# A change to a kernel

A Trainium2 kernel in Tile. Each change is traced through the code before it is run; then its result is given, and at the end why.

## The inputs

From the reference program:

~~~python
D_MODEL = 1024
BATCH = 1
SEQ = 128
DEPTH = 2
DEC_BATCH = 1
DEC_SEQ = 1024
PAST_LEN = 128
GRID_W = 64
HEAD_DIM = 64
N_ATT_HEADS = 4
ATT_WIDTH = N_ATT_HEADS * 2 * HEAD_DIM
N_FOURIER_GROUPS = 4
FOURIER_GROUP_DIM = 64
FOURIER_WIDTH = N_FOURIER_GROUPS * FOURIER_GROUP_DIM
N_GMLP_HEADS = 4
GMLP_HEAD_DIM = 64
GMLP_WIDTH = N_GMLP_HEADS * GMLP_HEAD_DIM
CHUNK = 128
MIX_WIDTH = ATT_WIDTH + FOURIER_WIDTH + GMLP_WIDTH
IN_WIDTH = 4 * ATT_WIDTH + 2 * FOURIER_WIDTH + 3 * GMLP_WIDTH
ROPE_THETA = 10000.0
DEEPNORM_ALPHA = (2.0 * DEPTH) ** 0.25
DEEPNORM_BETA = (8.0 * DEPTH) ** -0.25
LN_EPS = 1e-5
RMS_EPS = 1e-5
BLOCK_Q = 128
kernel_name = 'hybrid_diffattn_fnet_gmlp_flow_step'
_drawn_inputs = setup_inputs
def setup_inputs(seed: int = 0) -> dict:
    key = jax.random.key(seed)
    ks = jax.random.split(key, 20)
    f32 = jnp.float32
    def nrm(k, shape, s):
        return jax.random.normal(k, shape, f32) * s
    return {
        'x_prompt': nrm(ks[0], (BATCH, SEQ, D_MODEL), 1.0),
        'x_sample': nrm(ks[1], (DEC_BATCH, DEC_SEQ, D_MODEL), 1.0),
        'c': nrm(ks[2], (DEC_BATCH, D_MODEL), 1.0),
        'cache_k': nrm(ks[3], (DEC_BATCH, DEPTH, N_ATT_HEADS, PAST_LEN, 2 * HEAD_DIM), 1.0),
        'cache_v': nrm(ks[4], (DEC_BATCH, DEPTH, N_ATT_HEADS, PAST_LEN, 2 * HEAD_DIM), 1.0),
        'c_ctx': nrm(ks[5], (D_MODEL,), 1.0),
        'w_ada': nrm(ks[6], (DEPTH, D_MODEL, 3 * D_MODEL), D_MODEL ** -0.5),
        'b_ada': nrm(ks[7], (DEPTH, 3 * D_MODEL), 0.02),
        'w_in': nrm(ks[8], (DEPTH, D_MODEL, IN_WIDTH), D_MODEL ** -0.5),
        'w_out': nrm(ks[9], (DEPTH, MIX_WIDTH, D_MODEL), DEEPNORM_BETA * MIX_WIDTH ** -0.5),
        'lam_q1': nrm(ks[10], (DEPTH, HEAD_DIM), 0.1),
        'lam_k1': nrm(ks[11], (DEPTH, HEAD_DIM), 0.1),
        'lam_q2': nrm(ks[12], (DEPTH, HEAD_DIM), 0.1),
        'lam_k2': nrm(ks[13], (DEPTH, HEAD_DIM), 0.1),
        'subln_w': 1.0 + nrm(ks[14], (DEPTH, 2 * HEAD_DIM), 0.02),
        'fourier_w': nrm(ks[15], (DEPTH, N_FOURIER_GROUPS, FOURIER_GROUP_DIM, FOURIER_GROUP_DIM), FOURIER_GROUP_DIM ** -0.5),
        'gmlp_ws': nrm(ks[16], (DEPTH, N_GMLP_HEADS, CHUNK, CHUNK), CHUNK ** -0.5),
        'gmlp_bs': nrm(ks[17], (DEPTH, N_GMLP_HEADS, CHUNK), 0.02),
        'ln_g': 1.0 + nrm(ks[18], (DEPTH, D_MODEL), 0.02),
        'ln_b': nrm(ks[19], (DEPTH, D_MODEL), 0.02),
    }
def setup_inputs(seed=0):
    import zlib
    import numpy as np
    out = dict(_drawn_inputs(seed))
    spreads = {}
    factors = {'cache_k': 6.319,
     'cache_v': 5.984,
     'lam_q1': 8.0,
     'lam_k1': 8.0,
     'lam_q2': 5.034,
     'lam_k2': 4.164,
     'subln_w': 8.0,
     'gmlp_bs': 8.0}
    for name, (base, spread) in spreads.items():
        noise = np.random.default_rng([zlib.crc32(name.encode()), seed]).standard_normal(out[name].shape)
        drawn = base * np.exp(spread * noise) if base else spread * noise
        out[name] = __import__('jax').numpy.asarray(drawn.astype(out[name].dtype))
    for name, factor in factors.items():
        out[name] = (out[name] * factor).astype(out[name].dtype)
    return out
~~~

## The kernel

This version passes the check below.

~~~python
import math
from contextlib import ExitStack
import numpy as np
import concourse.bass as bass
import concourse.tile as tile
from concourse import mybir
from concourse._compat import with_exitstack
F32 = mybir.dt.float32
F32R = mybir.dt.float32r
AF = mybir.ActivationFunctionType
ALU = mybir.AluOpType
AX = mybir.AxisListType
D = 1024
L = 2
H = 4
SEQ_S = 1024
SEQ_P = 128
NT = 9
TOK = 1152
CH = 384
KT = 8
ALPHA = (2.0 * L) ** 0.25
LN_EPS = 1e-5
RMS_EPS = 1e-5
LAM_INIT = [0.8 - 0.6 * math.exp(-0.3 * l) for l in range(L)]
SWAP = [k ^ 16 for k in range(32)]
U_Q, U_K, U_V, U_G, U_F, U_GF, U_U, U_VM, U_GM = 0, 4, 8, 12, 16, 18, 20, 22, 24
def f(ap):
    return ap.bitcast(F32)
@with_exitstack
def backbone_step(ctx, tc, xs, xp, cT, w_ada, b_ada, w_in, w_out, ckT, cv, lamv, sub, wf, wsT, bsT,
                  ln_g, ln_b, cst, rope, dft, y_s, y_p, new_k, new_v):
    nc = tc.nc
    pe, dve, act, pool, sp = nc.tensor, nc.vector, nc.scalar, nc.gpsimd, nc.sync
    cp = ctx.enter_context(tc.tile_pool(name="cp", bufs=1))
    hp = ctx.enter_context(tc.tile_pool(name="hp", bufs=1))
    wp = ctx.enter_context(tc.tile_pool(name="wp", bufs=3))
    bp = ctx.enter_context(tc.tile_pool(name="bp", bufs=1))
    st = ctx.enter_context(tc.tile_pool(name="st", bufs=4))
    ps = ctx.enter_context(tc.tile_pool(name="ps", bufs=1, space=bass.MemoryType.PSUM))
    dr = ctx.enter_context(tc.tile_pool(name="dr", bufs=1, space=bass.MemoryType.DRAM))
    act.preload_act_table_set("natural_log_exp_and_others")
    def psS():
        return ps.tile([128, 3, 512], F32, name="S", tag="S", bufs=1)
    def psM(shape=(128, 512), name="mm"):
        return ps.tile(list(shape), F32, name=name, tag="mm", bufs=2)
    def psT(shape=(128, 512), name="tr"):
        return ps.tile(list(shape), F32, name=name, tag="tr", bufs=2)
    def psV(shape=(128, 512), name="pv"):
        return ps.tile(list(shape), F32, name=name, tag="pv", bufs=1)
    def tW(shape, name="w", dt=F32R):
        return wp.tile(list(shape), dt, name=name, tag="W", bufs=3)
    def tX(shape, name="x", dt=F32):
        return wp.tile(list(shape), dt, name=name, tag="X", bufs=4)
    def tB(tag, shape, name, dt=F32R):
        return bp.tile(list(shape), dt, name=name, tag=tag, bufs={"K": 1, "V": 2}[tag])
    def tR(shape=(128, TOK), name="r", dt=F32):
        return bp.tile(list(shape), dt, name=name, tag="R", bufs=4)
    def tP(shape=(128, TOK), name="p", dt=F32):
        return bp.tile(list(shape), dt, name=name, tag="P", bufs=4)
    def tA(shape=(128, 2, 2, 256), name="a", dt=F32R):
        return bp.tile(list(shape), dt, name=name, tag="A", bufs=3)
    def small(shape, name, bufs=3, dt=F32):
        return st.tile(list(shape), dt, name=name, tag=name, bufs=bufs)
    cs = cp.tile([128, 768], F32, name="cs")
    sp.dma_start(cs, cst)
    ident, onesm = cs[:, 0:128], cs[:, 128:256]
    bdC, bdnS = cs[:, 256:384], cs[:, 384:512]
    dftp = cs[:, 512:768]
    rp = cp.tile([128, 2, SEQ_S], F32, name="rp")
    sel = cp.tile([2, 2, 128], F32, name="sel")
    epsr = cp.tile([128, 1], F32, name="epsr")
    halfn = cp.tile([128, 1], F32, name="halfn")
    dve.memset(epsr, RMS_EPS)
    dve.memset(halfn, -0.5)
    for cnd in range(2):
        dve.tensor_copy(sel[:, cnd, :], ident[0:2, cnd:cnd + 1].to_broadcast([2, 128]))
    csil = cp.tile([128, KT, 2], F32, name="csil")
    modT = [cp.tile([128, 2, KT, 2], F32, name=f"modT{l}") for l in range(L)]
    gate_d = dr.tile([L, 2, D], F32, name="gate_d")
    x1_d = [dr.tile([128, D], F32, name=f"x1_{t}") for t in range(NT)]
    mix_d = [dr.tile([128, NT, KT, 128], F32, name=f"mix_{l}") for l in range(L)]
    neglam = cp.tile([128, L], F32, name="neglam")
    subs = cp.tile([128, L], F32, name="subs")
    def silu_c():
        c_in = small([128, KT * 2], "c_in", 1)
        sp.dma_start(c_in, cT)
        e = small([128, KT * 2], "c_e", 1)
        act.activation(e, c_in, AF.Exp, scale=-1.0)
        act.activation(e, e, AF.Ln, bias=1.0)
        act.activation(e, e, AF.Exp, scale=-1.0)
        dve.tensor_tensor(csil.rearrange("p k c -> p (k c)"), c_in, e, op=ALU.mult)
    def small_consts():
        lt = tX([128, 512], "lamt")
        sp.dma_start(lt, lamv.partition_broadcast(128))
        pr = tX([128, 256], "lamp")
        dve.tensor_tensor(pr, lt[:, 0:256], lt[:, 256:512], op=ALU.mult)
        s = small([128, 4], "lams", 1)
        dve.tensor_reduce(s, pr.rearrange("p (a d) -> p a d", a=4), axis=AX.X, op=ALU.add)
        act.activation(s, s, AF.Exp)
        sb = small([128, L], "subi", 1)
        sp.dma_start(sb, sub)
        for l in range(L):
            dve.scalar_tensor_tensor(neglam[:, l:l + 1], s[:, L + l:L + l + 1], -LAM_INIT[l], s[:, l:l + 1],
                                     op0=ALU.add, op1=ALU.subtract)
            dve.tensor_scalar(subs[:, l:l + 1], sb[:, l:l + 1], 1.0 - LAM_INIT[l], None, op0=ALU.mult)
    def mods(l, part):
        ba = tX([2, D], "ba")
        sp.dma_start(ba, b_ada[l, part * D:(part + 1) * D].partition_broadcast(2))
        acc = [psM((2, 512), "macc") for _ in range(2)]
        for kt in range(KT):
            w = tX([128, D], "wada")
            sp.dma_start(w, w_ada[l, kt * 128:(kt + 1) * 128, part * D:(part + 1) * D])
            for n in range(2):
                pe.matmul(acc[n], lhsT=csil[:, kt, :], rhs=w[:, n * 512:(n + 1) * 512],
                          start=kt == 0, stop=kt == KT - 1)
        for n in range(2):
            dve.tensor_tensor(ba[:, n * 512:(n + 1) * 512], acc[n], ba[:, n * 512:(n + 1) * 512], op=ALU.add)
        if part == 2:
            sp.dma_start(gate_d[l], ba)
            return
        pt = psT((128, KT, 2), "modt")
        for kt in range(KT):
            pe.transpose(pt[:, kt, :], ba[:, kt * 128:(kt + 1) * 128], ident[0:2, 0:2])
        if part == 1:
            dve.tensor_scalar(modT[l][:, 1], pt, 1.0, None, op0=ALU.add)
        else:
            dve.tensor_copy(modT[l][:, 0], pt)
    def norm_stats(src):
        bs = small([128, 2, 6], "bns")
        for i in range(2):
            dve.bn_stats(bs[:, i], src[:, i * 512:(i + 1) * 512])
        mv = small([128, 2], "mv")
        dve.bn_aggr(mv, bs)
        rs = small([128, 2], "rs")
        dve.tensor_scalar(rs[:, 0:1], mv[:, 1:2], LN_EPS, None, op0=ALU.add)
        pool.tensor_tensor(rs[:, 1:2], rs[:, 0:1], halfn, op=ALU.pow)
        return mv[:, 0:1], rs[:, 1:2]
    def normalize(dst, src):
        mu, rstd = norm_stats(src)
        dve.tensor_scalar(dst, src, mu, rstd, op0=ALU.subtract, op1=ALU.mult)
    Hc = {}
    def new_h():
        for c in range(3):
            Hc[c] = hp.tile([128, 2, KT, CH], F32R, name=f"H{c}", tag=f"H{c}", bufs=1)
    def make_h(l, t, xn):
        cnd = 1 if t == 8 else 0
        c, o = t // 3, (t % 3) * 128
        h32 = tX([128, KT, 128], "h32")
        for half in range(2):
            pt = psT((128, 4, 128), "xt")
            for j in range(4):
                kt = half * 4 + j
                pe.transpose(pt[:, j, :], xn[:, kt * 128:(kt + 1) * 128], ident)
            for j in range(4):
                kt = half * 4 + j
                sc, sh = modT[l][:, 1, kt, cnd:cnd + 1], modT[l][:, 0, kt, cnd:cnd + 1]
                if half == 0:
                    act.activation(h32[:, kt], pt[:, j], AF.Identity, bias=sh, scale=sc)
                else:
                    dve.tensor_scalar(h32[:, kt], pt[:, j], sc, sh, op0=ALU.mult, op1=ALU.add)
        hi, lo = Hc[c][:, 0, :, o:o + 128], Hc[c][:, 1, :, o:o + 128]
        act.activation(hi, h32, AF.Copy)
        pool.tensor_tensor(lo, h32, f(hi), op=ALU.subtract)
    def load_unit(l, u, hi, lo):
        raw = tX([128, KT, 128], "wraw")
        sp.dma_start(raw, w_in[l, u].rearrange("p (k m) -> p k m", k=KT))
        act.activation(hi, raw, AF.Copy)
        pool.tensor_tensor(lo, raw, f(hi), op=ALU.subtract)
    def load_w128(l, u):
        w = tW([128, 2, KT, 128], "w128")
        load_unit(l, u, w[:, 0], w[:, 1])
        return w
    def load_w256(l, u):
        whi, wlo = tW([128, KT, 256], "whi"), tW([128, KT, 256], "wlo")
        for j in range(2):
            load_unit(l, u + j, whi[:, :, j * 128:(j + 1) * 128], wlo[:, :, j * 128:(j + 1) * 128])
        return whi, wlo
    def mm_dims(w, c):
        z = psM((128, CH), "z")
        n = 0
        for kt in range(KT):
            for a, b in ((0, 0), (0, 1), (1, 0)):
                pe.matmul(z, lhsT=w[:, a, kt, :], rhs=Hc[c][:, b, kt, :], start=n == 0, stop=n == 23)
                n += 1
        return z
    def mm_tok(whi, wlo, ts):
        z = psM((128, len(ts), 256), "zt")
        for i, t in enumerate(ts):
            c, o = t // 3, (t % 3) * 128
            n = 0
            for kt in range(KT):
                for a, b in ((0, 0), (0, 1), (1, 0)):
                    pe.matmul(z[:, i, :], lhsT=Hc[c][:, a, kt, o:o + 128],
                              rhs=(whi, wlo)[b][:, kt, :], start=n == 0, stop=n == 23)
                    n += 1
        return z
    def silu_to(dst, z, tmp):
        act.activation(tmp, z, AF.Exp, scale=-1.0)
        act.activation(tmp, tmp, AF.Ln, bias=1.0)
        act.activation(tmp, tmp, AF.Exp, scale=-1.0)
        dve.tensor_tensor(dst, z, tmp, op=ALU.mult)
    def rotate(w, scale, name):
        rt = tR(name=name)
        rpp = small([128, 128], name + "p", 2)
        for c in range(3):
            z = mm_dims(w, c)
            n = CH if c < 2 else 256
            zz = tX([128, CH], "zz")
            sh = tX([128, CH], "sh")
            act.activation(zz, z, AF.Copy, scale=scale)
            if c == 2:
                act.activation(rpp, zz[:, 256:384], AF.Copy)
            sl = slice(c * CH, c * CH + n)
            dve.stream_shuffle(sh[:, :n], zz[:, :n], mask=SWAP)
            pool.tensor_tensor(sh[:, :n], sh[:, :n], rp[:, 1, sl], op=ALU.mult)
            pool.tensor_tensor(zz[:, :n], zz[:, :n], rp[:, 0, sl], op=ALU.mult)
            dve.tensor_tensor(rt[:, sl], zz[:, :n], sh[:, :n], op=ALU.add)
        return rt, rpp
    def head_k(l, h):
        kr, kp = rotate(load_w128(l, U_K + h), 1.0, "kr")
        sp.dma_start(kr[:, SEQ_S:], ckT[l, h])
        sp.dma_start(new_k[l, h], kp)
        K = tB("K", [128, 2, TOK], "K")
        for m, a, b in ((0, 0, 64), (1, 64, 0)):
            act.activation(K[a:a + 64, m], kr[a:a + 64], AF.Copy)
            pool.tensor_tensor(K[b:b + 64, m], kr[a:a + 64], f(K[a:a + 64, m]), op=ALU.subtract)
        return K, kp
    def head_q(l, h):
        return rotate(load_w128(l, U_Q + h), 0.125, "qr")
    def head_v(l, h):
        w = load_w128(l, U_V + h)
        vT = tR(name="vT")
        for c in range(3):
            z = mm_dims(w, c)
            act.activation(vT[:, c * CH:(c + 1) * CH], z, AF.Copy)
        V = tB("V", [128, 2, NT, 128], "V")
        vp = small([128, 128], "vp", 2)
        vc = small([128, 128], "vc", 2)
        sp.dma_start(vc, cv[l, h])
        for g in range(2):
            pt = psT((128, 4, 128), "vt")
            for j in range(4):
                t = 4 * g + j
                pe.transpose(pt[:, j], vT[:, t * 128:(t + 1) * 128], ident)
            sl = slice(4 * g, 4 * g + 4)
            act.activation(V[:, 0, sl], pt, AF.Copy)
            dve.tensor_tensor(V[:, 1, sl], pt, f(V[:, 0, sl]), op=ALU.subtract)
        pt = psT((128, 128), "vtp")
        pe.transpose(pt, vT[:, SEQ_S:], ident)
        act.activation(vp, pt, AF.Copy)
        sp.dma_start(new_v[l, h], vp)
        act.activation(V[:, 0, 8], vc, AF.Copy)
        dve.tensor_tensor(V[:, 1, 8], vc, f(V[:, 0, 8]), op=ALU.subtract)
        return V, vp
    def head_g(l, h):
        w = load_w128(l, U_G + h)
        gs = tR(name="gs")
        for c in range(3):
            z = mm_dims(w, c)
            silu_to(gs[:, c * CH:(c + 1) * CH], z, tX([128, CH], "gt"))
        return gs
    def softmax_diff(l, p1, p2, zz, name):
        rz = small([128, 2], "rz")
        dve.reciprocal(rz, zz)
        pool.tensor_scalar(p2, p2, rz[:, 1:2], neglam[:, l:l + 1], op0=ALU.mult, op1=ALU.mult)
        dve.scalar_tensor_tensor(p1, p1, rz[:, 0:1], p2, op0=ALU.mult, op1=ALU.add)
    def finish_o(l, o, ms, n, gs, sl):
        sq = tX([128, 256], "sq")
        act.activation(sq[:, :n], o, AF.Square)
        pe.matmul(ms, lhsT=onesm, rhs=sq[:, :n], start=True, stop=True)
        dve.scalar_tensor_tensor(gs[:, sl], o, subs[:, l:l + 1], gs[:, sl], op0=ALU.mult, op1=ALU.mult)
        act.activation(sq[:, :n], ms, AF.Ln, bias=epsr)
        act.activation(sq[:, :n], sq[:, :n], AF.Exp, scale=-0.5)
        pool.tensor_tensor(gs[:, sl], gs[:, sl], sq[:, :n], op=ALU.mult)
    def attention(l, h, K, kp, qr, qp, V, vp, gs):
        for p in range(4):
            qs = slice(p * 256, (p + 1) * 256)
            Q = tX([128, 3, 256], "Q", F32R)
            act.activation(Q[0:64, 0], qr[0:64, qs], AF.Copy)
            act.activation(Q[64:128, 0], qr[0:64, qs], AF.Copy)
            act.activation(Q[64:128, 1], qr[64:128, qs], AF.Copy)
            act.activation(Q[0:64, 1], qr[64:128, qs], AF.Copy)
            pool.tensor_tensor(Q[0:64, 2], qr[0:64, qs], f(Q[0:64, 0]), op=ALU.subtract)
            pool.tensor_tensor(Q[64:128, 2], qr[64:128, qs], f(Q[64:128, 1]), op=ALU.subtract)
            aa = []
            for i in range(2):
                zz = small([128, 2], "zz2", 4)
                pm = []
                ql = slice(i * 128, (i + 1) * 128)
                for m in range(2):
                    S = psS()
                    r = slice(64 * m, 64 * m + 64)
                    for n in range(3):
                        pe.matmul(S[:, n, :CH], lhsT=Q[:, m, ql], rhs=K[:, m, n * CH:(n + 1) * CH],
                                  start=True, stop=False)
                        pe.matmul(S[:, n, :CH], lhsT=Q[r, 2, ql], rhs=K[r, m, n * CH:(n + 1) * CH],
                                  start=False, stop=True)
                    nm = small([128, 1], "nm", 4)
                    dve.tensor_reduce(nm, S[:, :, :CH], axis=AX.XY, op=ALU.max, negate=True)
                    P = tP(name="P")
                    act.activation(P.rearrange("p (c k) -> p c k", c=3), S[:, :, :CH], AF.Exp, bias=nm,
                                   accum_out=zz[:, m:m + 1])
                    pm.append(P)
                softmax_diff(l, pm[0], pm[1], zz, "s")
                aa.append(pm[0])
            pv = psV((128, 2, 256), "pv")
            for g in range(5):
                kts = [2 * g, 2 * g + 1] if g < 4 else [8]
                n = len(kts)
                pt = psT((128, 2, 256), "at")
                for j, kt in enumerate(kts):
                    for i in range(2):
                        pe.transpose(pt[:, j, i * 128:(i + 1) * 128], aa[i][:, kt * 128:(kt + 1) * 128], ident)
                A = tA()
                act.activation(A[:, 0, :n], pt[:, :n], AF.Copy)
                dve.tensor_tensor(A[:, 1, :n], pt[:, :n], f(A[:, 0, :n]), op=ALU.subtract)
                for j, kt in enumerate(kts):
                    for e, (a, b) in enumerate(((0, 0), (0, 1), (1, 0))):
                        pe.matmul(pv[:, 0, :], lhsT=V[:, a, kt, :], rhs=A[:, b, j, :],
                                  start=kt == 0 and e == 0, stop=kt == 8 and e == 2)
            finish_o(l, pv[:, 0, :], pv[:, 1, :], 256, gs, qs)
        nm = small([128, 2], "nmp", 2)
        zz = small([128, 2], "zzp", 2)
        P = tX([128, 2, 128], "Pp")
        for m in range(2):
            S = psT((128, 128), "sp")
            r = slice(64 * m, 64 * m + 64)
            pe.matmul(S, lhsT=qp[r, :], rhs=kp[r, :], start=True, stop=True)
            dve.tensor_reduce(nm[:, m:m + 1], S, axis=AX.X, op=ALU.max, negate=True)
            act.activation(P[:, m], S, AF.Exp, bias=nm[:, m:m + 1], accum_out=zz[:, m:m + 1])
        softmax_diff(l, P[:, 0], P[:, 1], zz, "p")
        pt = psT((128, 128), "atp")
        pe.transpose(pt, P[:, 0], ident)
        aT = tX([128, 128], "aTp")
        act.activation(aT, pt, AF.Copy)
        pv = psV((128, 2, 128), "pvp")
        pe.matmul(pv[:, 0], lhsT=vp, rhs=aT, start=True, stop=True)
        finish_o(l, pv[:, 0], pv[:, 1], 128, gs, slice(SEQ_S, TOK))
        sp.dma_start(mix_d[l][:, :, h, :], gs.rearrange("p (t k) -> p t k", t=NT))
    TG = [[0, 1], [2, 3], [4, 5], [6, 7], [8]]
    def local_u(l):
        w = load_w256(l, U_U)
        ug = tB("V", [128, NT, 256], "ug", F32)
        for ts in TG:
            z = mm_tok(*w, ts)
            act.activation(ug[:, ts[0]:ts[-1] + 1], z, AF.Copy)
        w = load_w256(l, U_GM)
        for ts in TG:
            z = mm_tok(*w, ts)
            t = tX([128, 2, 256], "gmt")[:, :len(ts)]
            g = tX([128, 2, 256], "gmg")[:, :len(ts)]
            silu_to(g, z, t)
            sl = ug[:, ts[0]:ts[-1] + 1]
            pool.tensor_tensor(sl, sl, g, op=ALU.mult)
        return ug
    def local_gf(l):
        gsf = []
        for j in range(2):
            w = load_w128(l, U_GF + j)
            g = tR(name="gsf")
            for c in range(3):
                z = mm_dims(w, c)
                silu_to(g[:, c * CH:(c + 1) * CH], z, tX([128, CH], "gft"))
            gsf.append(g)
        return gsf
    def local_gmlp(l, ug):
        w = load_w256(l, U_VM)
        vm = tB("K", [128, NT, 256], "vm", F32)
        for ts in TG:
            z = mm_tok(*w, ts)
            act.activation(vm[:, ts[0]:ts[-1] + 1], z, AF.Copy)
        ws = tX([128, H, 128], "ws")
        sp.dma_start(ws, wsT[l])
        wsr = tW([128, 2, H, 128], "wsr")
        act.activation(wsr[:, 0], ws, AF.Copy)
        pool.tensor_tensor(wsr[:, 1], ws, f(wsr[:, 0]), op=ALU.subtract)
        bs = small([128, H], "bs", 1)
        sp.dma_start(bs, bsT[l])
        mv = small([128, NT * H, 2], "mvv", 1)
        for t in range(NT):
            for h in range(H):
                b6 = small([128, 6], "b6", 4)
                dve.bn_stats(b6, vm[:, t, h * 64:(h + 1) * 64])
                dve.bn_aggr(mv[:, t * H + h], b6)
        rs = small([128, NT * H], "rsv", 1)
        dve.tensor_scalar(rs, mv[:, :, 1], LN_EPS, None, op0=ALU.add)
        pool.tensor_tensor(rs, rs, halfn.to_broadcast([128, NT * H]), op=ALU.pow)
        for t in range(NT):
            for h in range(H):
                i = t * H + h
                sl = vm[:, t, h * 64:(h + 1) * 64]
                dve.tensor_scalar(sl, sl, mv[:, i, 0:1], rs[:, i:i + 1], op0=ALU.subtract, op1=ALU.mult)
        for j in range(2):
            vh = tP((128, NT, 128), "vh", F32R)
            vl = tP((128, NT, 128), "vl", F32R)
            src = vm[:, :, j * 128:(j + 1) * 128]
            act.activation(vh, src, AF.Copy)
            pool.tensor_tensor(vl, src, f(vh), op=ALU.subtract)
            mg = tR((128, NT, 128), "mg")
            for hh in range(2):
                h = 2 * j + hh
                for t0, t1 in ((0, 5), (5, 9)):
                    s = psM((128, t1 - t0, 64), "sg")
                    n = 0
                    for a, v in ((0, vh), (0, vl), (1, vh)):
                        pe.matmul(s, lhsT=wsr[:, a, h, :], rhs=v[:, t0:t1, hh * 64:(hh + 1) * 64],
                                  start=n == 0, stop=n == 2)
                        n += 1
                    dve.scalar_tensor_tensor(mg[:, t0:t1, hh * 64:(hh + 1) * 64], s, bs[:, h:h + 1],
                                             ug[:, t0:t1, h * 64:(h + 1) * 64], op0=ALU.add, op1=ALU.mult)
            mt = tP((128, NT, 128), "mt")
            for t0 in (0, 4, 8):
                n = min(4, NT - t0)
                pt = psT((128, 4, 128), "mtt")
                for i in range(n):
                    pe.transpose(pt[:, i], mg[:, t0 + i], ident)
                act.activation(mt[:, t0:t0 + n], pt[:, :n], AF.Copy)
            sp.dma_start(mix_d[l][:, :, 6 + j, :], mt)
    def split(hi, lo, src, eng=None):
        act.activation(hi, src, AF.Copy)
        (eng or pool).tensor_tensor(lo, src, f(hi), op=ALU.subtract)
    def fourier_weights(l, j):
        wt = small([128, 64], "wft", 1)
        sp.dma_start(wt, wf[l, j])
        bd = tX([128, 2, 128], "bd")
        pool.memset(bd, 0.0)
        for q, m in enumerate((bdC, bdnS)):
            pw = psT((128, 64), "pw")
            pe.matmul(pw, lhsT=m, rhs=wt, start=True, stop=True)
            for g in range(2):
                r = slice(64 * g, 64 * g + 64)
                dve.tensor_copy(bd[r, q, 64 * g:64 * g + 64], pw[r])
        bdr = small([128, 2, 2, 128], "bdr", 1, F32R)
        split(bdr[:, 0], bdr[:, 1], bd)
        return bd, bdr
    def local_fourier(l, gsf):
        w = load_w256(l, U_F)
        ff = tB("V", [128, NT, 256], "ff", F32)
        for ts in TG:
            z = mm_tok(*w, ts)
            act.activation(ff[:, ts[0]:ts[-1] + 1], z, AF.Copy)
        tab = {}
        for hl in range(2):
            for hf in range(2):
                tab[0, hl, hf] = tP((128, 2, 512), "tab", F32R)
        tk = tB("K", [128, 4, 512], "tabk")
        for hf in range(2):
            tab[1, 0, hf] = tk[:, 2 * hf:2 * hf + 2]
            tab[1, 1, hf] = tA((128, 2, 512), "tab1")
        for key, t in tab.items():
            pool.dma_start(t, dft[key].rearrange("p (a n) -> p a n", a=2))
        for j in range(2):
            cj = slice(j * 128, (j + 1) * 128)
            bd, bdr = fourier_weights(l, j)
            fo = tW((128, 4, 4, 128), "fo")
            for eo, op in enumerate((ALU.add, ALU.subtract)):
                t = tX((128, 4, 128), "fot")
                dve.tensor_tensor(t, ff[:, 0:4, cj], ff[:, 4:8, cj], op=op)
                split(fo[:, 2 * eo], fo[:, 2 * eo + 1], t)
            PQ = tW((128, 2, 2, 2, 256), "PQ")
            e512 = small([128, 1], "e512", 2)
            for eo in range(2):
                s = psM((128, 2, 256), "dft")
                n = 0
                for lt in range(4):
                    for a, b in ((0, 0), (0, 1), (1, 0)):
                        pe.matmul(s, lhsT=fo[:, 2 * eo + a, lt, :], rhs=tab[eo, b, lt // 2][:, lt % 2, :],
                                  start=n == 0, stop=n == 11)
                        n += 1
                act.activation(PQ[:, 0, :, eo, :], s, AF.Copy)
                dve.tensor_tensor(PQ[:, 1, :, eo, :], s, f(PQ[:, 0, :, eo, :]), op=ALU.subtract)
                if eo == 0:
                    act.activation(e512, s[:, 1, 0:1], AF.Copy)
                    dve.memset(f(PQ[:, 0, 1, 0, 0:1]), 0.0)
                    dve.memset(f(PQ[:, 1, 1, 0, 0:1]), 0.0)
            uv = []
            for q in range(2):
                s = psM((128, 2, 256), "uv")
                for n, (a, b) in enumerate(((0, 0), (0, 1), (1, 0))):
                    pe.matmul(s, lhsT=bdr[:, a, q, :], rhs=PQ[:, b, q], start=n == 0, stop=n == 2)
                uv.append(s)
            u512 = psT((128, 2), "u512")
            pe.matmul(u512[:, 0:1], lhsT=bd[:, 0], rhs=e512, start=True, stop=True)
            vs = tX((128, 2, 256), "vs")
            act.activation(vs, uv[1], AF.Copy)
            F = tR(name="F")
            dve.tensor_tensor(F[:, 0:512].rearrange("p (k e) -> p e k", e=2), uv[0], vs, op=ALU.add)
            dve.tensor_tensor(F[:, 1022:513:-2], uv[0][:, 0, 1:], vs[:, 0, 1:], op=ALU.subtract)
            dve.tensor_tensor(F[:, 1023:512:-2], uv[0][:, 1], vs[:, 1], op=ALU.subtract)
            act.activation(F[:, 512:513], u512[:, 0:1], AF.Copy)
            s = psT((128, 256), "dftp")
            pe.matmul(s, lhsT=ff[:, 8, cj], rhs=dftp, start=True, stop=True)
            pq = tX((128, 256), "pqp")
            act.activation(pq, s, AF.Copy)
            s = psT((128, 128), "up")
            for q in range(2):
                pe.matmul(s, lhsT=bd[:, q], rhs=pq[:, q * 128:(q + 1) * 128], start=q == 0, stop=q == 1)
            act.activation(F[:, SEQ_S:], s, AF.Copy)
            pool.tensor_tensor(F, F, gsf[j], op=ALU.mult)
            sp.dma_start(mix_d[l][:, :, 4 + j, :], F.rearrange("p (t k) -> p t k", t=NT))
    def load_w_out(l):
        wo = {}
        h2 = hp.tile([128, 6, D], F32R, name="wo2", tag="H2", bufs=1)
        for kt in range(3):
            wo[kt] = (h2[:, 2 * kt], h2[:, 2 * kt + 1])
        for kt in range(3, 6):
            t = tB("K" if kt == 3 else "V", [128, 2, D], "wob")
            wo[kt] = (t[:, 0], t[:, 1])
        for kt in range(6, 8):
            wo[kt] = (tP((128, D), "woh", F32R), tP((128, D), "wol", F32R))
        for kt in range(KT):
            raw = tX((128, D), "woraw")
            sp.dma_start(raw, w_out[l, kt * 128:(kt + 1) * 128, :])
            split(wo[kt][0], wo[kt][1], raw, dve if kt % 2 else pool)
        return wo
    def out_proj(l):
        wo = load_w_out(l)
        gt = []
        for cnd in range(2):
            t = tR((128, D), "gate")
            sp.dma_start(t, gate_d[l, cnd:cnd + 1, :].partition_broadcast(128))
            gt.append(t)
        lng, lnb = tR((128, D), "lng"), tR((128, D), "lnb")
        sp.dma_start(lng, ln_g[l:l + 1].partition_broadcast(128))
        sp.dma_start(lnb, ln_b[l:l + 1].partition_broadcast(128))
        if l + 1 < L:
            new_h()
        for t in range(NT):
            mr = tX((128, KT, 128), "mr")
            sp.dma_start(mr, mix_d[l][:, t])
            mx = tW((128, 2, KT, 128), "mx")
            split(mx[:, 0], mx[:, 1], mr)
            x = tX((128, D), "xr")
            sp.dma_start(x, x1_d[t] if l else (xp if t == 8 else xs[t * 128:(t + 1) * 128]))
            r = tX((128, D), "rr")
            for n in range(2):
                z = psM((128, 512), "y")
                i = 0
                ns = slice(n * 512, (n + 1) * 512)
                for kt in range(KT):
                    for a, b in ((0, 0), (0, 1), (1, 0)):
                        pe.matmul(z, lhsT=mx[:, a, kt, :], rhs=wo[kt][b][:, ns], start=i == 0, stop=i == 23)
                        i += 1
                dve.tensor_tensor(r[:, ns], z, gt[1 if t == 8 else 0][:, ns], op=ALU.mult)
                dve.scalar_tensor_tensor(r[:, ns], x[:, ns], ALPHA, r[:, ns], op0=ALU.mult, op1=ALU.add)
            normalize(r, r)
            pool.tensor_tensor(r, r, lng, op=ALU.mult)
            pool.tensor_tensor(r, r, lnb, op=ALU.add)
            if l + 1 < L:
                sp.dma_start(x1_d[t], r)
                xn = tX((128, D), "xn")
                normalize(xn, r)
                make_h(l + 1, t, xn)
            else:
                sp.dma_start(y_p if t == 8 else y_s[t * 128:(t + 1) * 128], r)
    silu_c()
    mods(0, 1)
    mods(0, 0)
    small_consts()
    sp.dma_start(rp, rope)
    new_h()
    for t in range(NT):
        xn = tR((128, D), "x0")
        sp.dma_start(xn, xp if t == 8 else xs[t * 128:(t + 1) * 128])
        normalize(xn, xn)
        make_h(0, t, xn)
    for l in range(L):
        for h in range(H):
            K, kp = head_k(l, h)
            qr, qp = head_q(l, h)
            V, vp = head_v(l, h)
            gs = head_g(l, h)
            attention(l, h, K, kp, qr, qp, V, vp, gs)
        mods(l, 2)
        ug = local_u(l)
        gsf = local_gf(l)
        local_gmlp(l, ug)
        local_fourier(l, gsf)
        if l + 1 < L:
            mods(l + 1, 0)
            mods(l + 1, 1)
        out_proj(l)
def _constants():
    g = np.arange
    cst = np.zeros((128, 768), np.float32)
    cst[:, 0:128] = np.eye(128)
    cst[:, 128:256] = 1.0 / 128
    a = 2 * np.pi * (np.outer(g(64), g(64)) % 64) / 64
    for i in range(2):
        s = slice(64 * i, 64 * i + 64)
        cst[s, 256 + 64 * i:320 + 64 * i] = np.cos(a)
        cst[s, 384 + 64 * i:448 + 64 * i] = -np.sin(a)
    a = 2 * np.pi * (np.outer(g(128), g(128)) % 128) / 128
    cst[:, 512:640] = np.cos(a) / math.sqrt(128 * 64)
    cst[:, 640:768] = np.sin(a) / math.sqrt(128 * 64)
    inv = (np.float32(10000.0) ** (-g(16, dtype=np.float32) / np.float32(16))).astype(np.float32)
    tok = g(SEQ_S)
    rope = np.zeros((128, 2, SEQ_S), np.float32)
    for p in range(128):
        ax, half, fr = (p % 64) // 32, (p % 32) // 16, p % 16
        pos = (tok // 64 if ax == 0 else tok % 64).astype(np.float32)
        ang = (pos * inv[fr]).astype(np.float32).astype(np.float64)
        rope[p, 0] = np.cos(ang)
        rope[p, 1] = np.sin(ang) * (1 if half else -1)
    l = g(512)[:, None]
    dft = np.zeros((2, 512, 512), np.float64)
    for eo in range(2):
        k = (2 * g(256) + eo)[None, :]
        a = 2 * np.pi * ((l * k) % 1024) / 1024
        dft[eo, :, :256] = np.cos(a) / 256
        dft[eo, :, 256:] = np.sin(a) / 256
    dft[0, :, 256] = np.where(g(512) % 2, -1.0, 1.0) / 256
    dft = dft.astype(np.float32)
    hi = (dft.view(np.uint32) + np.uint32(0x7FF) + ((dft.view(np.uint32) >> 12) & 1)) & np.uint32(0xFFFFF000)
    hi = hi.view(np.float32)
    d = np.stack([hi, dft - hi], 1).reshape(2, 2, 2, 2, 128, 512)
    d = np.ascontiguousarray(d.transpose(0, 1, 2, 4, 3, 5).reshape(2, 2, 2, 128, 1024))
    return cst, rope, d
def kernel(**inputs):
    import concourse.bacc as bacc
    from concourse.bass_utils import run_bass_kernel_spmd
    a = {k: np.asarray(v) for k, v in inputs.items()}
    cst, rope, dft = _constants()
    arrays = {
        "xs": a["x_sample"][0],
        "xp": a["x_prompt"][0],
        "cT": np.stack([a["c"][0], a["c_ctx"]], -1).reshape(KT, 128, 2).transpose(1, 0, 2).reshape(128, 16),
        "w_ada": a["w_ada"],
        "b_ada": a["b_ada"].reshape(L, 1, 3 * D)[:, 0],
        "w_in": a["w_in"].reshape(L, KT, 128, 26, 128).transpose(0, 3, 2, 1, 4).reshape(L, 26, 128, 1024),
        "w_out": a["w_out"],
        "ckT": a["cache_k"][0].transpose(0, 1, 3, 2),
        "cv": a["cache_v"][0],
        "lamv": np.concatenate([a[n].reshape(-1) for n in ("lam_q1", "lam_q2", "lam_k1", "lam_k2")]).reshape(1, 512),
        "sub": a["subln_w"].T,
        "wf": a["fourier_w"].reshape(L, 2, 128, 64),
        "wsT": a["gmlp_ws"].transpose(0, 3, 1, 2),
        "bsT": a["gmlp_bs"].transpose(0, 2, 1),
        "ln_g": a["ln_g"],
        "ln_b": a["ln_b"],
        "cst": cst,
        "rope": rope,
        "dft": dft,
    }
    outs = {"y_s": (SEQ_S, D), "y_p": (SEQ_P, D), "new_k": (L, H, 128, SEQ_P), "new_v": (L, H, SEQ_P, 128)}
    arrays = {f"in_{k}_dram": np.ascontiguousarray(v) for k, v in arrays.items()}
    nc = bacc.Bacc("TRN2", target_bir_lowering=False, num_devices=1)
    args = [nc.dram_tensor(k, v.shape, mybir.dt.from_np(v.dtype), kind="ExternalInput").ap()
            for k, v in arrays.items()]
    args += [nc.dram_tensor(f"out_{k}_dram", s, F32, kind="ExternalOutput").ap() for k, s in outs.items()]
    with tile.TileContext(nc) as tc:
        backbone_step(tc, *args)
    r = run_bass_kernel_spmd(nc, [arrays], core_ids=[0]).results[0]
    o = {k: r[f"out_{k}_dram"] for k in outs}
    return (o["y_p"][None], o["y_s"][None], o["new_k"].transpose(0, 1, 3, 2)[None], o["new_v"][None])
~~~

## The check

Each version is built for the chip and then run in the instruction-level simulator with its race detector on. The run must end, and the outputs must be finite and agree with the reference within bounds. A version can fail by a data race, a semaphore race, a deadlock, NaN or inf, wrong values, a read of memory that it has not written, or a refusal by the build. The simulator fills memory that was never written with NaN and refuses most reads of bytes that still belong to an earlier tile. Tile gives a tile its slot at its first write; tiles of one tag take their slots in the order in which the code first writes them, while other ready work may be reordered; a deadlock over slots is found when the kernel is built.

## Change 1, to the kernel above

~~~diff
--- before.py
+++ after.py
@@ -25,6 +25,8 @@
 LAM_INIT = [0.8 - 0.6 * math.exp(-0.3 * l) for l in range(L)]
 SWAP = [k ^ 16 for k in range(32)]
 U_Q, U_K, U_V, U_G, U_F, U_GF, U_U, U_VM, U_GM = 0, 4, 8, 12, 16, 18, 20, 22, 24
+X_TAGS = {"wraw": ("wr", 2), "woraw": ("wr", 2), "wada": ("wr", 2), "tabr": ("wr", 2), "zz": ("z", 4), "sh": ("z", 4), "gt": ("z", 4),
+          "gft": ("z", 4), "vT": ("z", 4), "Q": ("Q", 2), "sq": ("sq", 2), "Pp": ("sq", 2), "aTp": ("sq", 2)}
 def f(ap):
     return ap.bitcast(F32)
 @with_exitstack
@@ -51,7 +53,8 @@
     def tW(shape, name="w", dt=F32R):
         return wp.tile(list(shape), dt, name=name, tag="W", bufs=3)
     def tX(shape, name="x", dt=F32):
-        return wp.tile(list(shape), dt, name=name, tag="X", bufs=4)
+        tag, bufs = X_TAGS.get(name, ("X", 2))
+        return wp.tile(list(shape), dt, name=name, tag=tag, bufs=bufs)
     def tB(tag, shape, name, dt=F32R):
         return bp.tile(list(shape), dt, name=name, tag=tag, bufs={"K": 1, "V": 2}[tag])
     def tR(shape=(128, TOK), name="r", dt=F32):
@@ -59,7 +62,7 @@
     def tP(shape=(128, TOK), name="p", dt=F32):
         return bp.tile(list(shape), dt, name=name, tag="P", bufs=4)
     def tA(shape=(128, 2, 2, 256), name="a", dt=F32R):
-        return bp.tile(list(shape), dt, name=name, tag="A", bufs=3)
+        return bp.tile(list(shape), dt, name=name, tag="A", bufs=2)
     def small(shape, name, bufs=3, dt=F32):
         return st.tile(list(shape), dt, name=name, tag=name, bufs=bufs)
     cs = cp.tile([128, 768], F32, name="cs")
@@ -68,13 +71,10 @@
     bdC, bdnS = cs[:, 256:384], cs[:, 384:512]
     dftp = cs[:, 512:768]
     rp = cp.tile([128, 2, SEQ_S], F32, name="rp")
-    sel = cp.tile([2, 2, 128], F32, name="sel")
     epsr = cp.tile([128, 1], F32, name="epsr")
     halfn = cp.tile([128, 1], F32, name="halfn")
     dve.memset(epsr, RMS_EPS)
     dve.memset(halfn, -0.5)
-    for cnd in range(2):
-        dve.tensor_copy(sel[:, cnd, :], ident[0:2, cnd:cnd + 1].to_broadcast([2, 128]))
     csil = cp.tile([128, KT, 2], F32, name="csil")
     modT = [cp.tile([128, 2, KT, 2], F32, name=f"modT{l}") for l in range(L)]
     gate_d = dr.tile([L, 2, D], F32, name="gate_d")
@@ -230,25 +230,23 @@
         return rotate(load_w128(l, U_Q + h), 0.125, "qr")
     def head_v(l, h):
         w = load_w128(l, U_V + h)
-        vT = tR(name="vT")
+        V = tB("V", [128, 2, NT, 128], "V")
+        vp = small([128, 128], "vp", 2)
+        vc = small([128, 128], "vc", 1)
+        sp.dma_start(vc, cv[l, h])
         for c in range(3):
             z = mm_dims(w, c)
-            act.activation(vT[:, c * CH:(c + 1) * CH], z, AF.Copy)
-        V = tB("V", [128, 2, NT, 128], "V")
-        vp = small([128, 128], "vp", 2)
-        vc = small([128, 128], "vc", 2)
-        sp.dma_start(vc, cv[l, h])
-        for g in range(2):
-            pt = psT((128, 4, 128), "vt")
-            for j in range(4):
-                t = 4 * g + j
-                pe.transpose(pt[:, j], vT[:, t * 128:(t + 1) * 128], ident)
-            sl = slice(4 * g, 4 * g + 4)
-            act.activation(V[:, 0, sl], pt, AF.Copy)
-            dve.tensor_tensor(V[:, 1, sl], pt, f(V[:, 0, sl]), op=ALU.subtract)
-        pt = psT((128, 128), "vtp")
-        pe.transpose(pt, vT[:, SEQ_S:], ident)
-        act.activation(vp, pt, AF.Copy)
+            vT = tX([128, CH], "vT")
+            act.activation(vT, z, AF.Copy)
+            pt = psT((128, 3, 128), "vt")
+            for j in range(3):
+                pe.transpose(pt[:, j], vT[:, j * 128:(j + 1) * 128], ident)
+            n = 3 if c < 2 else 2
+            sl = slice(3 * c, 3 * c + n)
+            act.activation(V[:, 0, sl], pt[:, :n], AF.Copy)
+            if c == 2:
+                act.activation(vp, pt[:, 2], AF.Copy)
+            dve.tensor_tensor(V[:, 1, sl], pt[:, :n], f(V[:, 0, sl]), op=ALU.subtract)
         sp.dma_start(new_v[l, h], vp)
         act.activation(V[:, 0, 8], vc, AF.Copy)
         dve.tensor_tensor(V[:, 1, 8], vc, f(V[:, 0, 8]), op=ALU.subtract)
@@ -448,8 +446,11 @@
         for hf in range(2):
             tab[1, 0, hf] = tk[:, 2 * hf:2 * hf + 2]
             tab[1, 1, hf] = tA((128, 2, 512), "tab1")
-        for key, t in tab.items():
-            pool.dma_start(t, dft[key].rearrange("p (a n) -> p a n", a=2))
+        for eo in range(2):
+            for hf in range(2):
+                raw = tX((128, 2, 512), "tabr")
+                sp.dma_start(raw, dft[eo, hf].rearrange("p (a n) -> p a n", a=2))
+                split(tab[eo, 0, hf], tab[eo, 1, hf], raw)
         for j in range(2):
             cj = slice(j * 128, (j + 1) * 128)
             bd, bdr = fourier_weights(l, j)
@@ -612,10 +613,7 @@
         dft[eo, :, 256:] = np.sin(a) / 256
     dft[0, :, 256] = np.where(g(512) % 2, -1.0, 1.0) / 256
     dft = dft.astype(np.float32)
-    hi = (dft.view(np.uint32) + np.uint32(0x7FF) + ((dft.view(np.uint32) >> 12) & 1)) & np.uint32(0xFFFFF000)
-    hi = hi.view(np.float32)
-    d = np.stack([hi, dft - hi], 1).reshape(2, 2, 2, 2, 128, 512)
-    d = np.ascontiguousarray(d.transpose(0, 1, 2, 4, 3, 5).reshape(2, 2, 2, 128, 1024))
+    d = dft.reshape(2, 2, 2, 128, 512).transpose(0, 1, 3, 2, 4).reshape(2, 2, 128, 1024)
     return cst, rope, d
 def kernel(**inputs):
     import concourse.bacc as bacc
@@ -645,7 +643,7 @@
     }
     outs = {"y_s": (SEQ_S, D), "y_p": (SEQ_P, D), "new_k": (L, H, 128, SEQ_P), "new_v": (L, H, SEQ_P, 128)}
     arrays = {f"in_{k}_dram": np.ascontiguousarray(v) for k, v in arrays.items()}
-    nc = bacc.Bacc("TRN2", target_bir_lowering=False, num_devices=1)
+    nc = bacc.Bacc("TRN2", target_bir_lowering=False, num_devices=1, dynamic_dma_scratch_size=1024)
     args = [nc.dram_tensor(k, v.shape, mybir.dt.from_np(v.dtype), kind="ExternalInput").ap()
             for k, v in arrays.items()]
     args += [nc.dram_tensor(f"out_{k}_dram", s, F32, kind="ExternalOutput").ap() for k, s in outs.items()]
~~~

### Trace

**Step 1. The hunks, in order.**
- `X_TAGS`: a new table that sends named `tX` tiles to tags "wr" (2), "z" (4), "Q" (2) and "sq" (2).
- `tX`: every other name stays in tag "X", whose `bufs` goes from 4 to 2.
- `tA`: tag "A" goes from 3 to 2 slots.
- `sel` and its two copies are removed.
- `head_v`: `vT` becomes a [128, 384] tile in tag "z" per chunk and leaves tag "R". The transposes go three at a time, and `vc` has 1 slot.
- `local_fourier`: the table arrives raw in four "wr" tiles on `sp` and is split on chip. The `pool.dma_start` is gone.
- `_constants`: `d` is now (2, 2, 128, 1024), unsplit.
- `Bacc(... dynamic_dma_scratch_size=1024)`.

**Step 2. `sel`.** No remaining line reads `sel`. Closed.

**Step 3. Table layout.** `dft.reshape(2, 2, 2, 128, 512)` has axes eo, hf, a, p, n with l = 256hf + 128a + p. After the transpose, `dft[eo, hf]` is p by (a n). The matmul reads `tab[eo, b, lt // 2][:, lt % 2, :]`, so lt = 2hf + a, which matches for lt = 0, 1, 2 and 3. `split` writes each `hi` by ACT and `lo` by Pool, both in SBUF, and both halves of `tk` are written (hf 0 and 1). Every key of `tab` gets its bytes before the first matmul.

**Step 4. Slots for the table.** Four P tiles are first written in the order (hl, hf) = 00, 10, 01, 11, against 4 slots whose earlier holders (`vh`, `vl`, `mt`) finish in `local_gmlp`. The two `tab1` tiles fill both "A" slots, and attention has finished with them by then. `tabr` holds at most two "wr" slots, each freed by its own split. No cycle here.

**Step 5. `head_v` indices.** For c = 0, n = 3 and `sl` is 0..2. For c = 1 it is 3..5. For c = 2, n = 2 and `sl` is 6..7, while `pt[:, 2]` (tokens 1024..1151) goes to `vp`. Slot 8 of `V` still comes from `vc`. `pt` takes 1536 bytes, inside a 2 KiB bank. The DVE subtraction has one PSUM input, `pt`. The values are right.

**Step 6. Space.** Tag "X" was 4 × 4096 = 16384. Now X is 8192, wr 8192, z 6144, Q 6144 and sq 2048, in all 30720, growth 14336. Taken off: 4096 (A), 1024 (`sel`), 512 (`vc`). Net growth is 8704. The main pools come to: constants about 11600, H 73728, W 24576, the X group 30720, K 9216, V 18432, R 18432, P 18432, A 8192, small about 6900, total about 220200. The Trainium skill's SBUF page gives 224 KiB active, less the descriptor scratch. With 1024 of scratch that leaves 228352, about 8 KiB spare. No Pool-queue DMA remains to need the scratch. How the builder treats that parameter is not printed.

**Step 7. Tag "X" with two slots, Fourier.** `bd` lives until the `up` matmuls. `fot`, `fot`, `vs` and `pqp` pass one after another through the other slot, each freed before the next is required. Slots come from a free pool, so this runs.

**Step 8. Tags "sq", "Q", "z".** At the end of attention, `Pp` and then `aTp` take a slot of "sq". The last `sq` takes `Pp`'s slot after `pe.transpose(pt, P[:, 0], ident)`. Each rotate pass holds `zz` and `sh`, two of the four "z" slots. In `local_u`, `gmt` and `gmg` fill both X slots and are freed by the Pool multiply. All of these proceed.

**Step 9. `out_proj`, first trips.** At t = 0 the first writes to X are `mr`, `xr`, `rr`, `xn`, `h32`. `mr` takes s0 and is freed by its split. `xr` takes s1 and `rr` takes s0. After both halves `xr` is free, so `xn` takes s1. `rr` is free after `normalize(xn, r)` and the `x1_d` store, so `h32` takes s0. `h32` is freed once `act.activation(hi, h32, AF.Copy)` and the Pool subtraction have read it, with `Hc[0]` as destination. No other live tile holds tag "H0", so t = 0 to 2 run. For t = 3 to 5 the destination is `Hc[1]`, likewise free.

**Step 10. `out_proj`, t = 6, l = 0.** Does `Hc[2]` have a slot? `new_h` gives it `tag=f"H{c}", bufs=1`, that is "H2". `load_w_out` placed `h2 = hp.tile([128, 6, D], F32R, name="wo2", tag="H2", bufs=1)` in that single slot first. It holds `wo[0..2]`, which every trip reads in `rhs=wo[kt][b][:, ns]`, up to t = 8. So the first write of `Hc[2]`, at t = 6 (c = 6 // 3 = 2), must wait for the matmuls of t = 8. Until then `h32` of t = 6 cannot be freed, because its readers are exactly the writers of `Hc[2]`.

**Step 11. Does t = 7 progress meanwhile?** `h32`(6) holds s0. `mr`(7) takes s1 when `xn`(6) has been transposed, and its split frees s1. `xr`(7) takes s1. Then `dve.tensor_tensor(r[:, ns], z, ...)` is the first write of `rr`(7) and needs a third slot. `h32`(6) keeps s0, and `xr`(7) keeps s1 because its reader, `dve.scalar_tensor_tensor(r[:, ns], x[:, ns], ALPHA, r[:, ns], ...)`, comes after that write.

Nothing frees either slot. The matmuls of t = 8 are blocked as well: `mr`(8) comes after `rr`(7) in tag X, and the `z` tiles of t = 7 fill both "mm" slots. The cycle is `rr`(7) → `h32`(6) → `Hc[2]` → release of `wo2` → matmuls of t = 8 → `mr`(8) → `rr`(7).

**Step 12. The four-slot count, as a cross-check.** With 4 slots, `h32`(6) and `h32`(7) hold two, and `xr`(8) with `rr`(8) (in the slot `mr`(8) left) take the other two. The t = 8 matmuls then finish and `wo2` is released. Four slots were exactly enough; no reordering makes two enough, since first writes within a tag keep code order.

**Step 13. Weighing.** The layout, indices, space and other tags close. The cycle of step 11 depends on no timing and is met in the scheduling of the first layer's `out_proj`, so the build should find a deadlock over slots before any value is computed.

Verdict before the run: it deadlocks (chance of passing: 4 in 100).

### Result

The version deadlocked.

~~~text
DeadlockException: Deadlock detected!
Tile vc_8404 (needed by I-8405, InstDMACopy from kernel.py::236) is waiting for a slot of tag 'vc' (without tag= or offset=, a tile's tag is its name) of pool 'st' (bufs=1); all of that tag's slots are held by vc_7416.
Tile wft_12702 (needed by I-12703, InstDMACopy from kernel.py::423) is waiting for a slot of tag 'wft' (without tag= or offset=, a tile's tag is its name) of pool 'st' (bufs=1); all of that tag's slots are held by wft_12616.
Tile kr_7199 (needed by I-7298, InstDMACopy from kernel.py::222) is waiting for a slot of tag 'R' of pool 'bp' (bufs=4); all of that tag's slots are held by gate_6238, gate_6240, lnb_6243, lng_6242.
Tile V_7414 (needed by I-7519, InstActivation from kernel.py::251) is waiting for a slot of tag 'V' (without tag= or offset=, a tile's tag is its name) of pool 'bp' (bufs=2); all of that tag's slots are held by wob_6200, wob_6201.
Tile wraw_7410 (needed by I-7411, InstDMACopy from kernel.py::167) is waiting for a slot of tag 'wr' of pool 'wp' (bufs=2); all of that tag's slots are held by wraw_7195, wraw_7306.
Tile H2_6248 (needed by I-6982, InstActivation from kernel.py::163) is waiting for a slot of tag 'H2' (without tag= or offset=, a tile's tag is its name) of pool 'hp' (bufs=1); all of that tag's slots are held by wo2_6198.
Tile rr_6991 (needed by I-7017, InstTensorTensor from kernel.py::546) is waiting for a slot of tag 'X' of pool 'wp' (bufs=2); all of that tag's slots are held by h32_6963, xr_6989.
If the tiles on a line above must be live at the same time, raise bufs= for their tag or give some of them another tag.
  line 650, in kernel: with tile.TileContext(nc) as tc:
~~~

## Trying a fix

Steps 10 and 11 found this: rr_6991 waits on tag X, held by h32_6963 and xr_6989, while H2_6248 waits on wo2_6198. The repair must keep h32 out of X; tag "wr" has two 4096-byte slots idle during the trips, so no space is added.

~~~diff
--- before.py
+++ after.py
@@ -26,5 +26,5 @@
 SWAP = [k ^ 16 for k in range(32)]
 U_Q, U_K, U_V, U_G, U_F, U_GF, U_U, U_VM, U_GM = 0, 4, 8, 12, 16, 18, 20, 22, 24
-X_TAGS = {"wraw": ("wr", 2), "woraw": ("wr", 2), "wada": ("wr", 2), "tabr": ("wr", 2), "zz": ("z", 4), "sh": ("z", 4), "gt": ("z", 4),
+X_TAGS = {"wraw": ("wr", 2), "woraw": ("wr", 2), "wada": ("wr", 2), "tabr": ("wr", 2), "h32": ("wr", 2), "zz": ("z", 4), "sh": ("z", 4), "gt": ("z", 4),
           "gft": ("z", 4), "vT": ("z", 4), "Q": ("Q", 2), "sq": ("sq", 2), "Pp": ("sq", 2), "aTp": ("sq", 2)}
 def f(ap):
~~~

h32 of t = 6 and t = 7 fill "wr", while mr, xr, rr and xn pass through X. The matmuls of t = 8 need no "wr" slot, so wo2 is released, Hc[2] is written and h32 of t = 8 follows. Every layer-0 woraw precedes and every layer-1 wraw follows in code order, so no new cycle appears. The space total is unchanged; what remains is a fault the deadlock hid, such as the scratch parameter. Chance of passing: 88 in 100.

The patched version passed the check.

The run confirms that the deadlock is gone and that this version's values and space pass; it was not run on a chip. The patch cures the fault at no cost in space, but layer 1's first `wraw` loads now queue behind the last `h32` tiles. The slots were not "idle during the trips": the message shows them held by `wraw_7195` and `wraw_7306`. Nor must the repair keep `h32` out of "X": a third "X" slot, untried, would by hand also break the cycle, for 4096 bytes more.

## Why change 1 failed

The rule is one slot per live tile, with first writes of a tag in code order; it comes from the task's check. A tile whose readers wait for another tag's only slot keeps its own slot until that slot's holder is released, so the later trips must reach that release with the slots left. Before the change, the four "X" slots left enough; with two, `h32` of t = 6 and `xr` of t = 7 leave none for `rr` of t = 7.

On a chip. The build stops while the instructions are being ordered, so no program exists and nothing reaches a chip.

The trace in hindsight. Steps 10 and 11 decided it.

Step 12 is false in "Four slots were exactly enough". By hand, not run, three suffice: `h32` of t = 6 and t = 7 hold two, `mr` and then `xr` of t = 8 use the third, and the t = 8 matmuls fill two "mm" slots without needing `rr`, which releases `wo2`.

Step 8 is false in "freed by the Pool multiply" for `gmt`: its last reader is `dve.tensor_tensor(dst, z, tmp, op=ALU.mult)`; only `gmg` waits for the Pool.

The space sum of step 6 leaves out padding: with each slot padded to 32 bytes per partition, the small tiles take about 7600 bytes and the total is about 221000, which leaves about 7 KiB spare, not 8. The first run stopped at the deadlock and tested no values; the patched version passed with the table, `head_v` and scratch hunks in place, though no run tested one of them alone.

To carry over. When a change cuts a tag's slots, find the tiles of that tag whose readers wait for a slot of another tag, and count the slots the later trips need before that slot's holder is released.
